# A change to a kernel

A Trainium2 kernel in raw Bass. Each change is traced through the code before it is run; then its result is given, and at the end why.

## The inputs

From the reference program:

~~~python
D_MODEL = 2048
BATCH = 1
SEQ = 256
DEPTH = 1
DEC_BATCH = 8
DEC_SEQ = 8
PAST_LEN = 2048
PAGE_SIZE = 128
HEAD_DIM = 128
CONV_WIDTH = (D_MODEL * 3) // 8
POOL_WIDTH = D_MODEL // 4
CHUNK_WIDTH = D_MODEL - CONV_WIDTH - POOL_WIDTH
CONV_K = 3
CHUNK = 128
N_CHUNK_HEADS = CHUNK_WIDTH // HEAD_DIM
POOL_WINDOWS = (2, 4, 8, 16)
N_POOL_GROUPS = len(POOL_WINDOWS)
POOL_GROUP_DIM = POOL_WIDTH // N_POOL_GROUPS
POOL_BUF = max(POOL_WINDOWS) - 1
IN_WIDTH = 3 * CONV_WIDTH + 2 * CHUNK_WIDTH + POOL_WIDTH
N_EXPERT_GROUPS = 4
EXPERTS_PER_GROUP = 4
N_EXPERTS = N_EXPERT_GROUPS * EXPERTS_PER_GROUP
TOP_K_EXPERT = 2
D_EXPERT = D_MODEL // 4
ALPHA = (2 * DEPTH) ** 0.25
BETA = (8 * DEPTH) ** -0.25
LN_EPS = 1e-5
kernel_name = "hybrid_conv_chunkmlp_pool_hmoe_step"
_drawn_inputs = setup_inputs
def setup_inputs(seed: int = 0) -> dict:
    key = jax.random.key(seed)
    ks = jax.random.split(key, 26)
    f = jnp.float32
    nrm = lambda k, s: jax.random.normal(k, s, f)
    return {
        "x_prompt": nrm(ks[0], (BATCH, SEQ, D_MODEL)),
        "x_sample": nrm(ks[1], (DEC_BATCH, DEC_SEQ, D_MODEL)),
        "state_conv": nrm(ks[2], (DEPTH, DEC_BATCH, CONV_K - 1, CONV_WIDTH)),
        "state_pool": nrm(ks[3], (DEPTH, DEC_BATCH, POOL_BUF, POOL_WIDTH)),
        "w_in": nrm(ks[4], (DEPTH, D_MODEL, IN_WIDTH)) * D_MODEL ** -0.5,
        "conv_w": nrm(ks[5], (DEPTH, CONV_K, CONV_WIDTH)) * CONV_K ** -0.5,
        "sgu_ln_g": 1.0 + 0.1 * nrm(ks[6], (DEPTH, CHUNK_WIDTH)),
        "sgu_ln_b": 0.01 * nrm(ks[7], (DEPTH, CHUNK_WIDTH)),
        "sgu_w": nrm(ks[8], (DEPTH, N_CHUNK_HEADS, CHUNK, CHUNK)) * CHUNK ** -0.5,
        "sgu_b": 1.0 + 0.1 * nrm(ks[9], (DEPTH, N_CHUNK_HEADS, CHUNK)),
        "pool_w": nrm(ks[10], (DEPTH, N_POOL_GROUPS, POOL_GROUP_DIM, POOL_GROUP_DIM)) * POOL_GROUP_DIM ** -0.5,
        "pool_scale": 1.0 + 0.1 * nrm(ks[11], (DEPTH, POOL_WIDTH)),
        "w_out": nrm(ks[12], (DEPTH, D_MODEL, D_MODEL)) * (D_MODEL ** -0.5 * BETA),
        "ln1_g": 1.0 + 0.1 * nrm(ks[13], (DEPTH, D_MODEL)),
        "ln1_b": 0.01 * nrm(ks[14], (DEPTH, D_MODEL)),
        "router_group_w": nrm(ks[15], (DEPTH, D_MODEL, N_EXPERT_GROUPS)) * D_MODEL ** -0.5,
        "router_group_b": 0.01 * nrm(ks[16], (DEPTH, N_EXPERT_GROUPS)),
        "router_expert_w": nrm(ks[17], (DEPTH, D_MODEL, N_EXPERTS)) * D_MODEL ** -0.5,
        "router_expert_b": 0.01 * nrm(ks[18], (DEPTH, N_EXPERTS)),
        "expert_w_gate": nrm(ks[19], (DEPTH, N_EXPERTS, D_MODEL, D_EXPERT)) * D_MODEL ** -0.5,
        "expert_w_up": nrm(ks[20], (DEPTH, N_EXPERTS, D_MODEL, D_EXPERT)) * D_MODEL ** -0.5,
        "expert_w_down": nrm(ks[21], (DEPTH, N_EXPERTS, D_EXPERT, D_MODEL)) * (D_EXPERT ** -0.5 * BETA),
        "ln2_g": 1.0 + 0.1 * nrm(ks[22], (DEPTH, D_MODEL)),
        "ln2_b": 0.01 * nrm(ks[23], (DEPTH, D_MODEL)),
    }
def setup_inputs(seed=0):
    import zlib
    import numpy as np
    out = dict(_drawn_inputs(seed))
    spreads = {}
    factors = {'sgu_ln_b': 5.804,
     'ln1_b': 3.563,
     'router_group_b': 8.0,
     'router_expert_b': 14.886,
     'ln2_b': 5.779}
    for name, (base, spread) in spreads.items():
        noise = np.random.default_rng([zlib.crc32(name.encode()), seed]).standard_normal(out[name].shape)
        drawn = base * np.exp(spread * noise) if base else spread * noise
        out[name] = __import__('jax').numpy.asarray(drawn.astype(out[name].dtype))
    for name, factor in factors.items():
        out[name] = (out[name] * factor).astype(out[name].dtype)
    return out
~~~

## The kernel

This version passes the check below. Parts that the changes do not touch are left out, as marked.

~~~python
import concourse.bass as bass
from concourse import mybir
FP32 = mybir.dt.float32
F32R = mybir.dt.float32r
INT32 = mybir.dt.int32
ALU = mybir.AluOpType
ACT = mybir.ActivationFunctionType
AXX = mybir.AxisListType.X
P = 128
ALPHA = 2 ** 0.25
EPS = 1e-5
class Tally:
    def __init__(self, sem):
        self.sem, self.value, self.base, self.per = sem, 0, 0, None
    def inc(self, instruction):
        instruction.then_inc(self.sem, 1)
        self.value = self.value + 1
        self.base += 1
        return self.value
    def enter(self, turn, per):
        self.start, self.per = self.base, per
        self.value = self.base + turn * per
    def leave(self, turns):
        assert self.base - self.start == self.per, (self.base - self.start, self.per)
        self.base = self.value = self.start + self.per * turns
def hybrid_trunk_kernel(nc, x_prompt, x_sample, state_conv, state_pool, w_in, conv_w, sgu_ln_g,
# ... lines 27 to 30 left out
    D = x_prompt.shape[2]
    SEQ = x_prompt.shape[1]
    NB, NT = x_sample.shape[0:2]
    NTOK = SEQ + NB * NT
    TILES = [(0, P), (P, P), (SEQ, NTOK - SEQ)]
    KT = D // P
    CONV = state_conv.shape[3]
    POOL = state_pool.shape[3]
    CHW = D - CONV - POOL
    CT, HT, PT = CONV // P, CHW // P, POOL // P
    PBUF = state_pool.shape[2]
    WINDOWS = (2, 4, 8, 16)
    NG, NE = rg_w.shape[2], re_w.shape[2]
    EG = NE // NG
    F = w_gate.shape[3]
    FT = F // P
    GW = 2 * P
    CK = 8
    CH = CK * GW
    RING = 3
    G_P, G_V, G_U, G_H, G_C, G_B, G_O = 0, 2, 5, 8, 11, 14, 17
    G_END = G_O + D // GW
    CHUNKS1 = 2 * G_END
# ... lines 54 to 59 left out
    USE = {name: n for n, name in enumerate(uses)}
    USE_O = len(uses)
    USE_R = USE_O + 2 * (G_END - G_O)
    uses = ["bias"] + [f"r{i}{q}" for i in range(3) for q in range(4)] + ["lgT", "lg", "pos"]
    USE.update({name: USE_R + n for n, name in enumerate(uses)})
    USE_E = USE_R + len(uses)
    C = 80
    ROUNDS = -(-NTOK // C)
    STEPS = ROUNDS * NE
    ECH = 12
    LEAD = 6
    BIG = 4096.0
    KB = 1024
    base = (nc.sbuf_base + 63) // 64 * 64
    def at(name, offset, shape, dt=FP32):
        return nc.alloc_sbuf_tensor_at(name, shape, dt, offset=base + offset, align_bytes=4)
    RAW0 = 0
    RING_HI = RAW0 + 6 * 8 * KB
    RING_LO = RING_HI + 24 * KB
    TOK0 = RING_LO + 24 * KB
    XA = TOK0 + 24 * KB
    XT_B = KT * NTOK * 4
    YT_HI0, YT_LO0 = XA + 2 * XT_B, XA + 3 * XT_B
    MISC = XA + 4 * XT_B
    raw = [at(f"raw{s}", RAW0 + s * 8 * KB, [P, CH]) for s in range(6)]
    w_hi = [at(f"w_hi{s}", RING_HI + s * 8 * KB, [P, CH], F32R) for s in range(RING)]
    w_lo = [at(f"w_lo{s}", RING_LO + s * 8 * KB, [P, CH], F32R) for s in range(RING)]
    tok = at("tok", TOK0, [P, 3, D])
    brow = at("brow", TOK0, [P, 3, D])[64:65, 2, 0:HT * P].rearrange("p (h c) -> p h c", h=HT)
    xT_hi = at("xT_hi", XA, [P, KT, NTOK], F32R)
    xT_lo = at("xT_lo", XA + XT_B, [P, KT, NTOK], F32R)
    yT_hi = at("yT_hi", YT_HI0, [P, KT, NTOK], F32R)
    yT_lo = at("yT_lo", YT_LO0, [P, KT, NTOK], F32R)
    ROW = NTOK * 4
    T0 = RAW0 + 24 * KB
    ZW = 2 + SEQ + NB * (2 + NT)
    PW = PBUF + SEQ + NB * (PBUF + NT)
    zext = at("zext", T0, [P, CT, ZW])
# ... lines 98 to 122 left out
    par_nat = at("par_nat", PX1 + CT * (2 * NB + 2 + 2 * NB) * 4, [3 * CT + PT, P])
    lng = at("lng", XA, [P, D])
    lnb = at("lnb", XA + 8 * KB, [P, D])
    mixT = [at(f"mixT{s}", XA + 16 * KB + s * 2 * ROW, [P, 2, NTOK]) for s in range(3)]
    tmp = at("tmp", MISC, [P, PT, NTOK])
    CO = MISC + PT * ROW
    ident = at("ident", CO, [P, P])
    before = at("before", CO + 512, [P, P])
# ... lines 131 to 134 left out
    vstats = at("vstats", CO + 2208, [P, 3, 2, 6])
    vmv = at("vmv", CO + 2352, [P, 3, 2])
    vstd = at("vstd", CO + 2376, [P, 3])
    vrstd = at("vrstd", CO + 2388, [P, 3])
    rcount_i = at("rcount_i", CO + 2400, [P, 16], INT32)
    slots_i = at("slots_i", CO + 1536, [P, P], INT32)
    xstats = at("xstats", MISC, [P, 3, 8, 6])
    rg_nat = at("rg_nat", XA + 24064, [P, KT, NG])
    re_nat = at("re_nat", XA + 24320, [P, KT, NE])
    rw = at("rw", XA + 25344, [P, KT, NG + NE])
    rbias = at("rbias", XA + 26624, [1, NG + NE])
    x1T = at("x1T", XA + 26720, [P, KT, NTOK])
    rbias_all = at("rbias_all", XA + 48384, [1, NG + NE])
    yout = at("yout", XA + 16 * KB, [P, D])
    onehot = at("onehot", XA + 47232, [P, 3, C])
    xg = at("xg", XA + 48 * KB, [P, D])
    xgT_hi = at("xgT_hi", XA + 56 * KB, [P, KT, C], F32R)
    xgT_lo = at("xgT_lo", XA + 64 * KB, [P, KT, C], F32R)
    aT_hi = at("aT_hi", XA + 72 * KB, [P, FT, C], F32R)
    aT_lo = at("aT_lo", XA + 74 * KB, [P, FT, C], F32R)
    silu = at("silu", XA + 76 * KB, [P, F])
    a_sb = at("a_sb", XA + 78 * KB, [P, F])
    lgT = at("lgT", XA + 78 * KB, [NG + NE, 3 * P])
    yrows = [at(f"yrows{i}", RAW0 + 16 * KB * i, [P, 2, D]) for i in range(3)]
    small = [MISC + 576]
    def little(name, shape, dt=FP32):
        n = 4
        for d in shape[1:]:
            n *= d
        t = at(name, small[0], shape, dt)
        small[0] += n
        assert small[0] <= CO
        return t
    logits = little("logits", [P, 3, NG + NE])
    rank = little("rank", [P, 3, STEPS])
    facts = little("facts", [P, 3, NE, 3])
    token_i = little("token_i", [P, 2, 3], INT32)
    token = little("token", [P, 2, 3])
    earlier = little("earlier", [P, 4, 4])
    LG = NG + 1
    most_of = little("most_of", [P, 3 * LG])
    expd = little("expd", [P, 3, NG + NE])
    beaten = at("beaten", XA + 16 * KB, [P, 3 * LG, 4, 8])
    place_in = little("place_in", [P, 3, NG + NE])
    group_of = little("group_of", [P, 3, NG])
    mask = little("mask", [P, 3, NE])
    second = little("second", [P, 3, NE])
    gsum = little("gsum", [P, 3])
    esum = little("esum", [P, 3])
    gb_nat = little("gb_nat", [P, 2, KT])
    norm_bias = little("norm_bias", [P, 3])
    count_max = little("count_max", [P, 1])
    gather_row = little("gather_row", [P, 1], INT32)
    result_rows = little("result_rows", [P, STEPS], INT32)
    result_row = little("result_row", [P, 1], INT32)
    gates = little("gates", [P, STEPS])
    fullest = little("fullest", [P, 2], INT32)
    ps = nc.alloc_psum_tensor("ps", [P, 8, 512], FP32)
    S = nc.alloc_semaphore
    act_step = S("act_step")
    raw_full = [S(f"raw_full{s}") for s in range(6)]
    hi_ready, lo_ready = S("hi_ready"), S("lo_ready")
    w_used = S("w_used")
    x_in = [S(f"x_in{i}") for i in range(3)]
    pool_const = S("pool_const")
    par_in = S("par_in")
    sgu_in = S("sgu_in")
    state_in = S("state_in")
    tb_full = [S(f"tb_full{b}") for b in range(2)]
    tb_free = [S(f"tb_free{b}") for b in range(2)]
    xhi_ready = S("xhi_ready")
    pair_free = [S(f"pair_free{k}") for k in range(3)]
    dve_step = S("dve_step")
# ... lines 208 to 212 left out
    copy_out = S("copy_out")
    sp_turns, pool_turns = S("sp_turns"), S("pool_turns")
    rw_in = S("rw_in")
    gb_nat_in = S("gb_nat_in")
# ... lines 217 to 223 left out
    lgT_pad, lgT_ready, logits_ready = S("lgT_pad"), S("lgT_ready"), S("logits_ready")
# ... lines 225 to 230 left out
    gathered, scattered = S("gathered"), S("scattered")
# ... lines 232 to 238 left out
    ln2_in = S("ln2_in")
# ... lines 240 to 243 left out
    fin_ready = [S(f"fin_ready{i}") for i in range(3)]
    y_out = S("y_out")
    x1_dram = nc.dram_tensor("x1_rows", (NTOK, D), FP32).ap()
    y_dram = nc.dram_tensor("result_rows_dram", (2 * NTOK, D), FP32).ap()
    def tb(n):
        return n % 2, n // 2 + 1
    def wait_read(eng, *names):
        for name in names:
            b, full = tb(USE[name])
            eng.wait_ge(tb_free[b], full)
    def wait_group_read(eng, g):
        eng.wait_ge(pair_free[g % 3], g // 3 + 1)
    win_v = w_in[0].rearrange("(p t) n -> p t n", t=KT)
    wout_v = w_out[0].rearrange("(j p) n -> p j n", p=P)
    COL_P, COL_V = 3 * CONV + 2 * CHW, 3 * CONV + CHW
    x_tiles = [x_prompt[0, 0:P, :], x_prompt[0, P:SEQ, :], x_sample.rearrange("b t d -> (b t) d")]
    HALF_O = (1, 0)
    def wait_alone(eng, sem, value, turns):
        eng.wait_ge(sem, value)
        eng.sem_inc(turns, 1)
    def small_inputs(sp):
# ... lines 265 to 274 left out
        for b in range(NB):
            sp.dma_start(wsb_nat[NT * b:NT * (b + 1), :, NT * b:NT * (b + 1)],
                          sgu_w[0][:, 0:NT, 0:NT].rearrange("h t s -> t h s")).then_inc(sgu_in, 16)
        sp.dma_start(sg_g[:, :], sgu_ln_g[0:1, :].to_broadcast([P, CHW])).then_inc(gb_in, 16)
        sp.dma_start(sg_b[:, :], sgu_ln_b[0:1, :].to_broadcast([P, CHW])).then_inc(gb_in, 16)
        sp.dma_start(new_pool_sample[0][:, 0:PBUF - NT, :], state_pool[0][:, NT:PBUF, :])\
           .then_inc(copy_out, 16)
    def sp_program(sp):
        def load_x(i):
            m = TILES[i][1]
            sp.dma_start(tok[0:m, i, :], x_tiles[i]).then_inc(x_in[i], 16)
        load_x(0)
        load_x(1)
        for c in range(4):
# ... lines 289 to 292 left out
            if c >= RING:
                sp.wait_ge(lo_ready, c - RING + 1)
            g, h = c // 2, c % 2
            sp.dma_start(raw[c % 3][:, :].rearrange("p (t n) -> p t n", t=CK),
                         win_v[:, CK * h:CK * h + CK, COL_P + GW * g:COL_P + GW * (g + 1)])\
              .then_inc(raw_full[c % 3], 16)
        with sp.Fori(0, 5) as s:
            for i in range(6):
                c = 2 * G_V + 6 * s + i
                wait_alone(sp, lo_ready, c - RING + 1, sp_turns)
                k = (2 * G_V + i) % 3
                col = COL_V - CONV * s + GW * (i // 2)
                sp.dma_start(raw[k][:, :].rearrange("p (t n) -> p t n", t=CK),
                             win_v[:, CK * (i % 2):CK * (i % 2) + CK, bass.ds(col, GW)])\
                  .then_inc(raw_full[k], 16)
        def out_chunk(c, k, h, col):
            wait_alone(sp, lo_ready, c - RING + 1, sp_turns)
            sp.dma_start(raw[k][:, :].rearrange("p (t n) -> p t n", t=CK),
                         wout_v[:, CK * h:CK * h + CK, col]).then_inc(raw_full[k], 16)
        with sp.Fori(0, 2) as s:
            for i in range(6):
# ... lines 314 to 338 left out
    def group_products(pe, g, acts, halves, turn=0, turns_at=0, wait_half=None):
# ... lines 340 to 343 left out
        for n in range(2):
            if n and wait_half:
                pe.wait_ge(*wait_half)
            k = (2 * g + n) % 3
            pe.wait_ge(lo_ready, 2 * g + n + 1 + turn * (2 * turns_at))
            wh = w_hi[k][:, :].rearrange("p (t n) -> p t n", t=CK)
            wl = w_lo[k][:, :].rearrange("p (t n) -> p t n", t=CK)
# ... lines 351 to 360 left out
    def pe_mixer(pe):
        def bank_of(n, add=0):
            b, full = tb(n)
            if n >= 2:
                pe.wait_ge(tb_free[b], full - 1 + add)
            return b, ps[:, TB0 + b, :]
        pe.wait_ge(pool_const, 6)
# ... lines 368 to 375 left out
        X, Y = (xT_hi, xT_lo), (yT_hi, yT_lo)
# ... lines 377 to 481 left out
    def split_hi(act, c, turn=0, per=0):
        k = c % 3
        act.wait_ge(raw_full[k], 16 * (c // 3 + 1) + turn * (16 * per // 3))
        if c >= RING:
            act.wait_ge(w_used, c - RING + 1 + turn * per)
        act.activation(w_hi[k][:, :], raw[k][:, :], ACT.Copy).then_inc(hi_ready, 1)
    def split_lo(dve, c, turn=0, per=0):
        k = c % 3
        dve.wait_ge(hi_ready, c + 1 + turn * per)
        dve.tensor_tensor(w_lo[k][:, :], raw[k][:, :], w_hi[k][:, :].bitcast(FP32), ALU.subtract)\
           .then_inc(lo_ready, 1)
    def act_mixer(act):
        def copy_use(name, out, in_of):
            b, full = tb(USE[name])
            act.wait_ge(tb_full[b], full)
            act.activation(out, in_of(ps[:, TB0 + b, :]), ACT.Copy).then_inc(tb_free[b], 1)
        def copy_group(g, out):
            pair = g % 3
            act.wait_ge(w_used, 2 * g + 2)
            act.activation(out, ps[:, 2 * pair:2 * pair + 2, 0:NTOK], ACT.Copy)\
               .then_inc(pair_free[pair], 1)
        def y_hi(first, n):
            act.activation(yT_hi[:, first:first + n, :], tmp[:, 0:n, :], ACT.Copy).then_inc(yhi_ready, 1)
        for i, (t0, m) in enumerate(TILES):
            for q in range(4):
# ... lines 507 to 513 left out
        def sample_new(g2, width, hist):
            return g2.rearrange("p j (b t) -> p j b t", b=NB)[:, :, :, hist:hist + NT]
        for g in range(G_O + 1):
# ... lines 517 to 519 left out
            if g in (1, 2):
# ... lines 521 to 529 left out
                for f in range(2):
                    out = pext[:, 2 * k + f, PBUF + SEQ:PW].rearrange("p (b t) -> p b t", b=NB)
                    last = act.activation(out[:, :, PBUF:PBUF + NT],
                                          ps[:, 2 * k + f, SEQ:NTOK].rearrange("p (b t) -> p b t", b=NB),
                                          ACT.Copy)
                    last.then_inc(pair_free[k] if f else act_step, 1)
            if g == 2:
                copy_use("par", parT[:, :], lambda bank: bank[:, 0:3 * CT + PT])
                for j in range(PT):
# ... lines 539 to 541 left out
                    act.activation(out[:, :, 0:PBUF],
                                   ps[:, TB0 + b, P * j:P * j + NB * PBUF].rearrange("p (b t) -> p b t", b=NB),
                                   ACT.Copy).then_inc(tb_free[b] if j == PT - 1 else act_step, 1)
                copy_use("sconv", zstate[:, :, :],
                         lambda bank: bank[:, 0:CT * 2 * NB].rearrange("p (j c) -> p j c", j=CT))
# ... lines 547 to 566 left out
            if g == 6:
# ... lines 568 to 570 left out
                act.wait_ge(var_ready, 1)
                act.activation(vrstd[:, :], vstd[:, :], ACT.Sqrt).then_inc(std_ready, 1)
            if g == 7:
                act.wait_ge(vn_ready, 3)
# ... lines 575 to 588 left out
            if g == 17:
# ... lines 590 to 595 left out
                act.dma_start(new_conv_sample[0].rearrange("b r c -> (b r) c"), z_out[2:2 + 2 * NB, :])\
                   .then_inc(small_out, 16)
                act.dma_start(lng[:, :], ln1_g[0:1, :].to_broadcast([P, D])).then_inc(gb_in, 16)
                act.dma_start(lnb[:, :], ln1_b[0:1, :].to_broadcast([P, D])).then_inc(gb_in, 16)
                act.dma_start(rg_nat[:, :, :], rg_w[0].rearrange("(p t) n -> p t n", t=KT)).then_inc(rw_in, 16)
                act.dma_start(re_nat[:, :, :], re_w[0].rearrange("(p t) n -> p t n", t=KT)).then_inc(rw_in, 16)
                act.dma_start(rbias[:, 0:NG], rg_b[0:1, :]).then_inc(rw_in, 16)
                act.dma_start(rbias[:, NG:NG + NE], re_b[0:1, :]).then_inc(rw_in, 16)
        def copy_out_group(k, turn=0):
            g = G_O + k
            pair = g % 3
            act.wait_ge(w_used, 2 * g + 2 + 6 * turn)
            if k >= 3 or not isinstance(turn, int):
                b, full = tb(USE_O + 2 * k + 1)
                act.wait_ge(tb_full[b], full - 3 + 3 * turn)
            act.activation(mixT[k % 3][:, :, :], ps[:, 2 * pair:2 * pair + 2, 0:NTOK], ACT.Copy)\
               .then_inc(pair_free[pair], 1)
# ... lines 613 to 621 left out
        act.wait_ge(var_ready, 2)
        act.activation(vrstd[:, :], vstd[:, :], ACT.Sqrt).then_inc(std_ready, 1)
    def dve_mixer(dve):
        steps = Tally(dve_step)
        def link(instruction):
            dve.wait_ge(dve_step, steps.inc(instruction))
        def y_lo(first, n, count):
            dve.wait_ge(yhi_ready, count)
            dve.tensor_tensor(yT_lo[:, first:first + n, :], tmp[:, 0:n, :],
                              yT_hi[:, first:first + n, :].bitcast(FP32), ALU.subtract)\
               .then_inc(ylo_ready, 1)
            dve.wait_ge(ylo_ready, count)
        def norm_scale():
            dve.tensor_scalar(vstd[:, :], vmv[:, :, 1], EPS, None, ALU.add).then_inc(var_ready, 1)
        link(dve.memset(pext[:, :, :], 0.0))
        link(dve.memset(vmv[:, :, :], 1.0))
# ... lines 638 to 649 left out
        def samples(t, j, hist):
            return t[:, j, hist + SEQ:].rearrange("p (b t) -> p b t", b=NB)
        def new(t):
            return t[:, SEQ:NTOK].rearrange("p (b t) -> p b t", b=NB)
        for g in range(G_O + 2):
# ... lines 655 to 694 left out
            if g == 6:
# ... lines 696 to 704 left out
                for i, (t0, m) in enumerate(TILES):
# ... lines 706 to 708 left out
                    dve.scalar_tensor_tensor(out=vtok[0:m, i, :], in0=vtok[0:m, i, :],
                                             scalar=vrstd[0:m, i:i + 1], in1=sg_b[0:m, :],
                                             op0=ALU.mult, op1=ALU.add).then_inc(vn_ready, 1)
            if g in (7, 8, 9):
                k, pair = g - 7, (g - 2) % 3
# ... lines 714 to 765 left out
        def residual(k, turn=0):
# ... lines 767 to 771 left out
            dve.scalar_tensor_tensor(out=tok[:, 0:2, col], in0=tok[:, 0:2, col], scalar=ALPHA,
                                     in1=ps[:, TB0 + b, :].rearrange("p (i c) -> p i c", i=2),
                                     op0=ALU.mult, op1=ALU.add).then_inc(tb_free[b], 1)
            b2, full2 = tb(n + 1)
            dve.wait_ge(tb_full[b2], full2 + 3 * turn)
# ... lines 777 to 795 left out
        gain = gb_nat[:, 0, :].unsqueeze(2)
        dve.tensor_tensor(rw[:, :, 0:NG], rg_nat[:, :, :], gain.to_broadcast([P, KT, NG]), ALU.mult)\
           .then_inc(rw_ready, 1)
        dve.tensor_tensor(rw[:, :, NG:NG + NE], re_nat[:, :, :], gain.to_broadcast([P, KT, NE]), ALU.mult)\
           .then_inc(rw_ready, 1)
        dve.wait_ge(pool_const, 16)
        steps.inc(dve.tensor_copy(facts[:, :, :, 0], token[:, 0, :].unsqueeze(2).to_broadcast([P, 3, NE])))
        residual(6)
        residual(7)
        dve.wait_ge(dve_step, steps.value)
        for i, (t0, m) in enumerate(TILES):
            link(dve.bn_aggr(vmv[0:m, i, :], xstats[0:m, i, :, :].rearrange("p a b -> p (a b)")))
        norm_scale()
        dve.wait_ge(std_ready, 2)
        link(dve.reciprocal(vrstd[:, :], vrstd[:, :]))
        dve.scalar_tensor_tensor(out=norm_bias[:, :], in0=vmv[:, :, 0], scalar=-1.0, in1=vrstd[:, :],
                                 op0=ALU.mult, op1=ALU.mult).then_inc(norm_ready, 1)
        return steps, link
    RAW_BASE = [0, 0, 0]
    for c in range(CHUNKS1):
        RAW_BASE[c % 3] += 1
    def raw_slot(j):
        k = (j + 3) % 6
        return k, RAW_BASE[k] if k < 3 else 0
    HALVES, HRING, HC = 2 * ECH, 2 * RING, CH // 2
    def half(ring, m):
        k = (2 * CHUNKS1 + m) % HRING
        return ring[k // 2][:, HC * (k % 2):HC * (k % 2 + 1)]
    def x_use(n, q):
        b, full = tb(USE_E + q)
        return b, full + 2 * n
    def each_expert(eng, r, step):
        with eng.Fori(0, NE - 1) as e:
            step(r * NE + e, e, False)
        step(r * NE + NE - 1, NE - 1, True)
    def each_round(eng, one_round):
        one_round(0)
        eng.wait_ge(facts_ready, 1)
        most = eng.value_load(fullest[0:1, 0:1], min_val=0, max_val=NTOK)
        with eng.Fori(1, ROUNDS) as r:
            with eng.If(most > r * C):
                one_round(r)
    gate_v = w_gate[0].rearrange("e (p t) f -> p e t f", t=KT)
    up_v = w_up[0].rearrange("e (p t) f -> p e t f", t=KT)
    down_v = w_down[0].rearrange("e (j p) d -> p e j d", p=P)
    FH = F // 2
    def sp_expert(sp, n, e, first):
        one = bass.ds(e, 1)
        for j in range(ECH):
            k, base_ = raw_slot(j)
            if first and j == 3:
                sp.wait_ge(lo_ready, CHUNKS1)
            if first and j == 6:
                for i, (t0, m) in enumerate(TILES):
                    sp.wait_ge(x1_ready[i], 1)
                    sp.dma_start(x1_dram[t0:t0 + m, :], tok[0:m, i, :]).then_inc(x1_stored, 16)
            wait_alone(sp, lo_ready, CHUNKS1 - 10 + 2 * j + n * HALVES, sp_turns)
            if j < 4:
                dst, src = raw[k][:, :].rearrange("p (t f) -> p t f", t=4), gate_v[:, one, 4 * j:4 * j + 4, :]
            elif j < 8:
                h, t = (j - 4) // 2, 8 * (j % 2)
                dst = raw[k][:, :].rearrange("p (t f) -> p t f", t=8)
                src = up_v[:, one, t:t + 8, FH * h:FH * (h + 1)]
            else:
                dst, src = raw[k][:, :].rearrange("p (j d) -> p j d", j=1), down_v[:, one, j - 8:j - 7, :]
            sp.dma_start(dst, src.rearrange("p e t f -> p (e t) f")).then_inc(raw_full[k], 16)
    def sp_experts(sp):
        sp.wait_ge(ylo_ready, 7)
        sp.wait_ge(small_out, 16 * (4 + NB))
        sp_expert(sp, 0, 0, True)
        with sp.Fori(1, NE) as e:
            sp_expert(sp, e, e, False)
        sp.wait_ge(facts_ready, 1)
        most = sp.value_load(fullest[0:1, 0:1], min_val=0, max_val=NTOK)
        with sp.Fori(1, ROUNDS) as r:
            with sp.If(most > r * C):
                with sp.Fori(0, NE) as e:
                    sp_expert(sp, r * NE + e, e, False)
    def sp_finish(sp):
        sp.dma_start(lng[:, :], ln2_g[0:1, :].to_broadcast([P, D])).then_inc(ln2_in, 16)
        sp.dma_start(lnb[:, :], ln2_b[0:1, :].to_broadcast([P, D])).then_inc(ln2_in, 16)
        sp.wait_ge(experts_done, 1)
        for i, (t0, m) in enumerate(TILES):
            for w in range(2):
                sp.dma_start(yrows[i][0:m, w, :], y_dram.rearrange("(t w) d -> t w d", w=2)[t0:t0 + m, w, :])\
                  .then_inc(fin_in[i][w], 16)
        y_tiles = [y_prompt[0, 0:P, :], y_prompt[0, P:SEQ, :], y_sample.rearrange("b t d -> (b t) d")]
        for i, (t0, m) in enumerate(TILES):
            sp.wait_ge(fin_ready[i], 1)
            sp.dma_start(y_tiles[i], tok[0:m, i, :]).then_inc(y_out, 16)
        sp.wait_ge(y_out, 16 * 3)
        sp.wait_ge(copy_out, 16)
        sp.wait_ge(small_out, 16 * (4 + NB))
    def pool_experts(pool):
        pool.wait_ge(ylo_ready, 7)
        for k, src in enumerate((ln1_g, ln1_b)):
            pool.dma_start(gb_nat[:, k, :], src[0].rearrange("(p t) -> p t", t=KT)).then_inc(gb_nat_in, 16)
        for k in range(2):
# ... lines 894 to 899 left out
        for k in range(2):
            pool.tensor_copy(token[:, k, :], token_i[:, k, :]).then_inc(pool_const, 1)
        pool.wait_ge(w_used, CHUNKS1)
        pool.memset(xg[:, :], 0.0).then_inc(xg_zero, 1)
        pool.wait_ge(xg_zero, 1)
# ... lines 905 to 907 left out
        for i in (0, 2):
            m = TILES[i][1]
            pool.wait_ge(xg_ready[i], 1)
            pool.tensor_tensor(tok[0:m, i, :], tok[0:m, i, :], lnb[0:m, :], ALU.add).then_inc(x1_ready[i], 1)
        pool.wait_ge(x1_stored, 16 * 3)
        def gather(n):
            wait_alone(pool, rows_ready, n + 1, pool_turns)
            pool.indirect_dma_start(
                out=xg[0:C, :], out_offset=None, in_=x1_dram,
                in_offset=bass.IndirectOffsetOnAxis(ap=gather_row[0:C, 0:1], axis=0),
                bounds_check=NTOK - 1, oob_is_err=False).then_inc(gathered, 16)
        def step(n, e, last):
            if not last:
                gather(n + 1)
            if not (isinstance(n, int) and n == 0):
                wait_alone(pool, scattered, 16 * n, pool_turns)
                pool.sem_inc(yout_free, 1)
# ... lines 925 to 934 left out
        def one_round(r):
            gather(r * NE)
            step(r * NE, 0, False)
            with pool.Fori(1, NE - 1) as e:
                step(r * NE + e, e, False)
            step(r * NE + NE - 1, NE - 1, True)
        each_round(pool, one_round)
        pool.sem_inc(experts_done, 1)
    def pool_finish(pool):
        for w in range(2):
            pool.wait_ge(fin_in[2][w], 16)
        m = TILES[2][1]
        pool.tensor_tensor(yrows[2][0:m, 0, :], yrows[2][0:m, 0, :], yrows[2][0:m, 1, :], ALU.add)\
            .then_inc(fin_pair, 1)
        for i in range(2):
            pool.wait_ge(fin_gain, i + 1)
            pool.tensor_tensor(tok[:, i, :], tok[:, i, :], lnb[:, :], ALU.add).then_inc(fin_ready[i], 1)
    COUNTS = 5
    def pe_router(pe):
        pe.wait_ge(rw_in, 16 * 4)
        pe.wait_ge(gb_nat_in, 16 * 2)
        b, full = tb(USE["bias"])
        pe.wait_ge(tb_free[b], full - 1)
        for w, col, n in ((rg_nat, 0, NG), (re_nat, NG, NE)):
            out = ps[0:1, TB0 + b, col:col + n]
            for kt in range(KT):
                pe.matmul(out, gb_nat[:, 1, kt:kt + 1], w[:, kt, :], start=(kt == 0), stop=False)
            last = pe.matmul(out, ones[0:1, 0:1], rbias[:, col:col + n], start=False, stop=True)
        last.then_inc(tb_full[b], 1)
        for i, (t0, m) in enumerate(TILES):
            pe.wait_ge(t_ready[i], 1)
            for q in range(4):
                b, full = tb(USE[f"r{i}{q}"])
                pe.wait_ge(tb_free[b], full - 1)
                for t in range(4):
                    last = pe.transpose(ps[:, TB0 + b, P * t:P * t + m], tok[0:m, i, 4 * q + t::KT],
                                        ident[0:m, 0:m])
                last.then_inc(tb_full[b], 1)
        pe.wait_ge(rw_ready, 2)
        pe.wait_ge(bias_ready, 1)
        wait_read(pe, "r22", "r23")
        b, full = tb(USE["lgT"])
        out = ps[0:NG + NE, TB0 + b, 0:NTOK]
        for kt in range(KT):
            pe.matmul(out, rw[:, kt, :], x1T[:, kt, :], start=(kt == 0), stop=False)
        for i, (t0, m) in enumerate(TILES):
            last = pe.matmul(out[:, t0:t0 + m], rbias_all[:, :], ones[0:1, 0:m], start=False, stop=(i == 2))
        last.then_inc(tb_full[b], 1)
        b, full = tb(USE["lg"])
        pe.wait_ge(lgT_ready, 1)
        pe.wait_ge(lgT_pad, 1)
        for i in range(3):
            last = pe.transpose(ps[:, TB0 + b, (NG + NE) * i:(NG + NE) * (i + 1)], lgT[:, P * i:P * (i + 1)],
                                ident[0:NG + NE, 0:NG + NE])
        last.then_inc(tb_full[b], 1)
        pe.wait_ge(mask_ready, 1)
        b, full = tb(USE["pos"])
        pe.wait_ge(tb_free[b], full - 1)
        for i, (t0, m) in enumerate(TILES):
            out = ps[:, TB0 + b, NE * i:NE * (i + 1)]
            for i2 in range(i):
                pe.matmul(out, ones[:, :], mask[:, i2, :], start=(i2 == 0), stop=False)
            last = pe.matmul(out, before[0:m, :], mask[0:m, i, :], start=(i == 0), stop=True)
        last.then_inc(tb_full[b], 1)
        out = ps[:, COUNTS, 0:NE]
        for i, (t0, m) in enumerate(TILES):
            last = pe.matmul(out, ones[0:m, :], mask[0:m, i, :], start=(i == 0), stop=(i == 2))
        last.then_inc(counted, 1)
    GATE, UP, DOWN = 0, 1, 2
    HALF = (UP, GATE)
    def pe_experts(pe):
        def slots(n, e):
            pe.wait_ge(onehot_ready, n + 1)
            for i, (t0, m) in enumerate(TILES):
                fact = facts[0:m, i, e, :] if isinstance(e, int) else \
                    facts[0:m, i, bass.ds(e, 1), :].rearrange("p a b -> p (a b)")
                last = pe.matmul(ps[0:C, UP, 0:3], onehot[0:m, i, :], fact, start=(i == 0), stop=(i == 2))
            last.then_inc(slots_made, 1)
        def tokens(n, q):
            b, full = x_use(n, q)
            if q == 0:
                pe.wait_ge(gathered, 16 * n + 16)
            pe.wait_ge(tb_free[b], full - 1)
            for t in range(4):
                last = pe.transpose(ps[:, TB0 + b, C * t:C * (t + 1)], xg[0:C, 4 * q + t::KT],
                                    ident[0:C, 0:C])
            last.then_inc(tb_full[b], 1)
        def split_product(out, x, w, start, stop):
            pe.matmul(out, x[0], w[0], start=start, stop=False)
            pe.matmul(out, x[1], w[0], start=False, stop=False)
            return pe.matmul(out, x[0], w[1], start=False, stop=stop)
        def step(n, e, last_step):
            for m in range(HALVES):
                j, part = m // 2, m % 2
                pe.wait_ge(lo_ready, CHUNKS1 + m + 1 + n * HALVES)
                if j < 4:
                    b, full = x_use(n, j)
# ... lines 1032 to 1076 left out
        def one_round(r):
            n = r * NE
            slots(n, 0)
            for q in range(4):
                tokens(n, q)
            each_expert(pe, r, step)
        each_round(pe, one_round)
    def act_router(act):
        act.wait_ge(norm_ready, 1)
        act.activation(tok[:, 1, :], tok[:, 1, :], ACT.Identity, bias=norm_bias[:, 1:2],
                       scale=vrstd[:, 1:2]).then_inc(t_ready[1], 1)
        b, full = tb(USE["bias"])
        act.wait_ge(tb_full[b], full)
# ... lines 1090 to 1092 left out
        expert_hi(act, 0, 0)
        for i, (t0, m) in enumerate(TILES):
            for q in range(4):
                b, full = tb(USE[f"r{i}{q}"])
# ... lines 1097 to 1105 left out
        act.wait_ge(tb_free[b], full)
        act.sem_inc(lgT_ready, 1)
        b, full = tb(USE["lg"])
        act.wait_ge(tb_full[b], full)
        act.copy(logits[:, :, :].rearrange("p i n -> p (i n)"), ps[:, TB0 + b, 0:3 * (NG + NE)])\
           .then_inc(tb_free[b], 1)
        act.wait_ge(tb_free[b], full)
        act.sem_inc(logits_ready, 1)
        act.wait_ge(gexp_in, 1)
        act.activation(expd[:, :, :], expd[:, :, :], ACT.Exp).then_inc(gexp_out, 1)
    def expert_hi(act, n, m):
        j, ahead = m // 2 % ECH, m // HALVES
        s, base_ = raw_slot(j)
        act.wait_ge(raw_full[s], 16 * (base_ + j // 6 + 1 + 2 * ahead) + n * 32)
        back = CHUNKS1 - RING + 1 + m // 2 if isinstance(n, int) and n == 0 and m < HRING else \
            CHUNKS1 + m + 1 - HRING
        act.wait_ge(w_used, back + n * HALVES)
        act.copy(half(w_hi, m), raw[s][:, HC * (m % 2):HC * (m % 2 + 1)]).then_inc(hi_ready, 1)
    def act_experts(act):
        act.sem_inc(y_read, 1)
        def tokens_hi(n, q):
            b, full = x_use(n, q)
            act.wait_ge(tb_full[b], full)
            act.copy(xgT_hi[:, 4 * q:4 * q + 4, :],
                           ps[:, TB0 + b, 0:4 * C].rearrange("p (t c) -> p t c", t=4))\
               .then_inc(xg_hi_ready, 1)
        def step(n, e, last_step):
            for m in range(LEAD, HALVES + (0 if last_step else LEAD)):
                expert_hi(act, n, m)
                if m == 9:
                    act.wait_ge(w_used, CHUNKS1 + 8 + n * HALVES)
                    act.activation(silu[0:C, :], ps[0:C, GATE, :], ACT.Silu).then_inc(silu_ready, 1)
                if m in (15, 19):
                    h = (m - 15) // 4
                    act.wait_ge(aT_full, 2 * n + h + 1)
                    act.copy(aT_hi[:, 2 * h:2 * h + 2, :],
                                   ps[:, HALF[h], 0:2 * C].rearrange("p (t c) -> p t c", t=2)).then_inc(aT_hi_ready, 1)
                if m in (19, 21, 23, 25) and not last_step:
                    tokens_hi(n + 1, (m - 19) // 2)
            act.wait_ge(w_used, CHUNKS1 + HALVES + n * HALVES)
            act.wait_ge(yout_free, n + 1)
            for q in range(2):
# ... lines 1148 to 1150 left out
        def one_round(r):
            if not isinstance(r, int):
                for m in range(LEAD):
                    expert_hi(act, r * NE, m)
            for q in range(4):
                tokens_hi(r * NE, q)
            each_expert(act, r, step)
        each_round(act, one_round)
    def act_finish(act):
        for i in range(3):
            act.wait_ge(fin_var, i + 1)
            act.activation(vrstd[:, i:i + 1], vstd[:, i:i + 1], ACT.Sqrt).then_inc(fin_std, 1)
            if i < 2:
                act.wait_ge(fin_scale, i + 1)
                act.activation(tok[:, i, :], tok[:, i, :], ACT.Identity, bias=norm_bias[:, i:i + 1],
                               scale=vrstd[:, i:i + 1]).then_inc(fin_norm, 1)
    def dve_router(dve, steps, link):
        for i in (0, 2):
# ... lines 1169 to 1179 left out
        dve.wait_ge(xg_ready[1], 1)
        dve.tensor_tensor(tok[:, 1, :], tok[:, 1, :], lnb[:, :], ALU.add).then_inc(x1_ready[1], 1)
        for m in range(1, LEAD):
            expert_lo(dve, 0, m)
        def tt(out, a, b, op):
            link(dve.tensor_tensor(out, a, b, op))
# ... lines 1186 to 1192 left out
        SH = [P, 3 * LG, 4, 4]
# ... lines 1194 to 1201 left out
        def by(t):
            return t.rearrange("p i (g j) -> p i g j", g=NG)
# ... lines 1204 to 1212 left out
        steps.inc(dve.tensor_tensor(facts[:, :, :, 1], second[:, :, :],
                                    token[:, 1, :].unsqueeze(2).to_broadcast([P, 3, NE]), ALU.add))
        dve.wait_ge(gexp_out, 1)
        steps.inc(dve.tensor_reduce(gsum[:, :], expd[:, :, 0:NG], AXX, ALU.add))
        tt(expd[:, :, NG:NG + NE], expd[:, :, NG:NG + NE], mask[:, :, :], ALU.mult)
        link(dve.tensor_reduce(esum[:, :], expd[:, :, NG:NG + NE], AXX, ALU.add))
        tt(esum[:, :], esum[:, :], gsum[:, :], ALU.mult)
        link(dve.reciprocal(esum[:, :], esum[:, :]))
        tt(facts[:, :, :, 2], expd[:, :, NG:NG + NE],
           esum[:, :].unsqueeze(2).to_broadcast([P, 3, NE]), ALU.mult)
        b, full = tb(USE["pos"])
        dve.wait_ge(tb_full[b], full)
        dve.scalar_tensor_tensor(
            out=rank[:, :, 0:NE], in0=ps[:, TB0 + b, 0:3 * NE].rearrange("p (i e) -> p i e", i=3),
            scalar=1.0, in1=mask[:, :, :], op0=ALU.add, op1=ALU.mult).then_inc(tb_free[b], 1)
        dve.wait_ge(tb_free[b], full)
    def dve_more_rounds(dve, steps, link):
        for r in range(1, ROUNDS):
            link(dve.tensor_scalar(rank[:, :, NE * r:NE * (r + 1)], rank[:, :, 0:NE],
                                   -float(C * r), None, ALU.add))
        dve.wait_ge(counted, 1)
        link(dve.tensor_reduce(count_max[:, :], ps[:, COUNTS, 0:NE], AXX, ALU.max))
        link(dve.tensor_copy(fullest[:, 0:1], count_max[:, :]))
        dve.sem_inc(facts_ready, 1)
    def expert_lo(dve, n, m):
        s, _ = raw_slot(m // 2 % ECH)
        dve.wait_ge(hi_ready, CHUNKS1 + m + 1 + n * HALVES)
        dve.tensor_tensor(half(w_lo, m), raw[s][:, HC * (m % 2):HC * (m % 2 + 1)],
                          half(w_hi, m).bitcast(FP32), ALU.subtract).then_inc(lo_ready, 1)
    def dve_experts(dve, steps, link):
        def place(n):
            dve.tensor_tensor(onehot[:, :, :], slots[:, 0:C].unsqueeze(1).to_broadcast([P, 3, C]),
                              rank[:, :, bass.ds(n, 1)].to_broadcast([P, 3, C]), ALU.is_equal)\
               .then_inc(onehot_ready, 1)
        def rows(n):
            dve.wait_ge(slots_made, n + 1)
            dve.tensor_scalar(gather_row[0:C, :], ps[0:C, UP, 0:1], BIG, None, ALU.add)
            dve.tensor_scalar(result_rows[0:C, bass.ds(n, 1)], ps[0:C, UP, 1:2], BIG, None, ALU.add)
            dve.tensor_copy(gates[0:C, bass.ds(n, 1)], ps[0:C, UP, 2:3]).then_inc(rows_ready, 1)
        def tokens_lo(n, q):
            b, full = x_use(n, q)
            dve.wait_ge(xg_hi_ready, 4 * n + q + 1)
            dve.tensor_tensor(xgT_lo[:, 4 * q:4 * q + 4, :],
                              ps[:, TB0 + b, 0:4 * C].rearrange("p (t c) -> p t c", t=4),
                              xgT_hi[:, 4 * q:4 * q + 4, :].bitcast(FP32), ALU.subtract)\
               .then_inc(tb_free[b], 1)
        def step(n, e, last_step):
            if not last_step:
                place(n + 1)
            for m in range(LEAD, HALVES + (0 if last_step else LEAD)):
                expert_lo(dve, n, m)
                if m == 7 and not last_step:
                    rows(n + 1)
                if m in (13, 17):
                    h = (m - 13) // 4
                    col = slice(FH * h, FH * (h + 1))
                    dve.wait_ge(w_used, CHUNKS1 + 12 + 4 * h + n * HALVES)
                    if h == 0:
                        dve.wait_ge(silu_ready, n + 1)
# ... lines 1272 to 1284 left out
        def one_round(r):
            n = r * NE
            place(n)
            rows(n)
            if isinstance(r, int):
                dve_more_rounds(dve, steps, link)
            if not isinstance(r, int):
                for m in range(LEAD):
                    expert_lo(dve, n, m)
            for q in range(4):
                tokens_lo(n, q)
            each_expert(dve, r, step)
        each_round(dve, one_round)
    def dve_finish(dve):
        steps = Tally(fin_step)
        def link(instruction):
            dve.wait_ge(fin_step, steps.inc(instruction))
        def add_first(i):
            m = TILES[i][1]
            if i < 2:
                dve.wait_ge(fin_in[i][0], 16)
            else:
                dve.wait_ge(fin_pair, 1)
            link(dve.scalar_tensor_tensor(out=tok[0:m, i, :], in0=tok[0:m, i, :], scalar=ALPHA,
                                          in1=yrows[i][0:m, 0, :], op0=ALU.mult, op1=ALU.add))
        dve.wait_ge(ln2_in, 32)
        add_first(0)
        for i, (t0, m) in enumerate(TILES):
            x = tok[0:m, i, :]
            if i < 2:
                dve.wait_ge(fin_in[i][1], 16)
                link(dve.tensor_tensor(x, x, yrows[i][:, 1, :], ALU.add))
            if 1 <= i:
                dve.wait_ge(fin_norm, i)
                dve.tensor_tensor(tok[:, i - 1, :], tok[:, i - 1, :], lng[:, :], ALU.mult)\
                   .then_inc(fin_gain, 1)
            for q in range(4):
                steps.inc(dve.bn_stats(xstats[0:m, i, q, :], tok[0:m, i, 512 * q:512 * (q + 1)]))
            dve.wait_ge(fin_step, steps.value)
            link(dve.bn_aggr(vmv[0:m, i, :], xstats[0:m, i, 0:4, :].rearrange("p a b -> p (a b)")))
            dve.tensor_scalar(vstd[:, i:i + 1], vmv[:, i, 1:2], EPS, None, ALU.add).then_inc(fin_var, 1)
            if i < 2:
                add_first(i + 1)
            else:
                link(dve.scalar_tensor_tensor(out=x, in0=x, scalar=vmv[0:m, i, 0:1], in1=lng[0:m, :],
                                              op0=ALU.subtract, op1=ALU.mult))
            dve.wait_ge(fin_std, i + 1)
            link(dve.reciprocal(vrstd[:, i:i + 1], vrstd[:, i:i + 1]))
            if i < 2:
                dve.scalar_tensor_tensor(out=norm_bias[:, i:i + 1], in0=vmv[:, i, 0:1], scalar=-1.0,
                                         in1=vrstd[:, i:i + 1], op0=ALU.mult, op1=ALU.mult)\
                   .then_inc(fin_scale, 1)
            else:
                dve.scalar_tensor_tensor(out=x, in0=x, scalar=vrstd[0:m, i:i + 1], in1=lnb[0:m, :],
                                         op0=ALU.mult, op1=ALU.add).then_inc(fin_ready[i], 1)
    with nc.Block() as block:
        @block.sync
        def _(sp):
            sp_program(sp)
            sp_experts(sp)
            sp_finish(sp)
        @block.gpsimd
        def _(pool):
            pool_program(pool)
            pool_experts(pool)
            pool_finish(pool)
        @block.scalar
        def _(act):
            act_mixer(act)
            act_router(act)
            act_experts(act)
            act_finish(act)
        @block.tensor
        def _(pe):
            pe_mixer(pe)
            pe_router(pe)
            pe_experts(pe)
        @block.vector
        def _(dve):
            steps, link = dve_mixer(dve)
            dve_router(dve, steps, link)
            dve_experts(dve, steps, link)
            dve_finish(dve)
_INS = ["x_prompt", "x_sample", "state_conv", "state_pool", "w_in", "conv_w", "sgu_ln_g", "sgu_ln_b",
# ... lines 1369 to 1371 left out
def kernel(**inputs):
# ... lines 1373 to 1378 left out
    for name in _INS:
        a = np.ascontiguousarray(inputs[name])
        arrays[f"in_{name}"] = a
        args.append(nc.dram_tensor(f"in_{name}", a.shape, mb.dt.from_np(a.dtype),
# ... lines 1383 to 1385 left out
    depth, _, rows, conv = inputs["state_conv"].shape
# ... lines 1387 to 1390 left out
    for i, shape in enumerate(outs):
        args.append(nc.dram_tensor(f"out_{i}", shape, mb.dt.float32, kind="ExternalOutput").ap())
# ... lines 1393 to 1396 left out
~~~

## The check

Each version is built for the chip and then run in the instruction-level simulator with its race detector on. The run must end, and the outputs must be finite and agree with the reference within bounds. A version can fail by a data race, a semaphore race, a deadlock, NaN or inf, wrong values, a read of memory that it has not written, or a refusal by the build. The simulator fills memory that was never written with NaN and refuses most reads of bytes that still belong to an earlier tile. The race detector takes semaphore waits and drains, with what follows from them, as order. Queue order serves between TensorE's matmuls and transposes, except in the row-tile case below; on another engine it does not order a compute instruction's write after an earlier compute instruction's read, whatever the distance. It also counts as data races, when nothing orders them, two engines on one PSUM bank and 32-partition quadrant, reads included; two matmuls from different row tiles of one tiling mode into one bank and quadrant; and two Pool instructions in which different Q7 cores both read or both write the same 16 partitions, the cores being counted from each operand's start partition. A wait on an engine's compute instruction covers its earlier compute instructions. Most reads of SBUF or PSUM bytes last written under another tensor's name are refused, padding included.

## Change 1, to the kernel above

~~~diff
--- before.py
+++ after.py
@@ -82,6 +82,7 @@
     YT_HI0, YT_LO0 = XA + 2 * XT_B, XA + 3 * XT_B
     MISC = XA + 4 * XT_B
     raw = [at(f"raw{s}", RAW0 + s * 8 * KB, [P, CH]) for s in range(6)]
+    raw += [at(f"raw{6 + s}", XA + offset, [P, CH]) for s, offset in enumerate((0, 8 * KB, 32256))]
     w_hi = [at(f"w_hi{s}", RING_HI + s * 8 * KB, [P, CH], F32R) for s in range(RING)]
     w_lo = [at(f"w_lo{s}", RING_LO + s * 8 * KB, [P, CH], F32R) for s in range(RING)]
     tok = at("tok", TOK0, [P, 3, D])
@@ -146,7 +147,8 @@
     x1T = at("x1T", XA + 26720, [P, KT, NTOK])
     rbias_all = at("rbias_all", XA + 48384, [1, NG + NE])
     yout = at("yout", XA + 16 * KB, [P, D])
-    onehot = at("onehot", XA + 47232, [P, 3, C])
+    ln2g = at("ln2g", XA + 24064, [P, D])
+    ln2b = at("ln2b", XA + 40448, [P, D])
     xg = at("xg", XA + 48 * KB, [P, D])
     xgT_hi = at("xgT_hi", XA + 56 * KB, [P, KT, C], F32R)
     xgT_lo = at("xgT_lo", XA + 64 * KB, [P, KT, C], F32R)
@@ -184,6 +186,7 @@
     gb_nat = little("gb_nat", [P, 2, KT])
     norm_bias = little("norm_bias", [P, 3])
     count_max = little("count_max", [P, 1])
+    onehot = little("onehot", [P, 3, C])
     gather_row = little("gather_row", [P, 1], INT32)
     result_rows = little("result_rows", [P, STEPS], INT32)
     result_row = little("result_row", [P, 1], INT32)
@@ -192,7 +195,7 @@
     ps = nc.alloc_psum_tensor("ps", [P, 8, 512], FP32)
     S = nc.alloc_semaphore
     act_step = S("act_step")
-    raw_full = [S(f"raw_full{s}") for s in range(6)]
+    raw_full = [S(f"raw_full{s}") for s in range(9)]
     hi_ready, lo_ready = S("hi_ready"), S("lo_ready")
     w_used = S("w_used")
     x_in = [S(f"x_in{i}") for i in range(3)]
@@ -815,8 +818,8 @@
     for c in range(CHUNKS1):
         RAW_BASE[c % 3] += 1
     def raw_slot(j):
-        k = (j + 3) % 6
-        return k, RAW_BASE[k] if k < 3 else 0
+        k = (3, 4, 5, 0, 1, 2, 3, 4, 5, 6, 7, 8)[j]
+        return k, RAW_BASE[k] if k < 3 else 0, 2 if 3 <= k < 6 else 1, 1 if j >= 6 and k < 6 else 0
     HALVES, HRING, HC = 2 * ECH, 2 * RING, CH // 2
     def half(ring, m):
         k = (2 * CHUNKS1 + m) % HRING
@@ -842,14 +845,17 @@
     def sp_expert(sp, n, e, first):
         one = bass.ds(e, 1)
         for j in range(ECH):
-            k, base_ = raw_slot(j)
+            k, _, fills, _ = raw_slot(j)
             if first and j == 3:
                 sp.wait_ge(lo_ready, CHUNKS1)
             if first and j == 6:
                 for i, (t0, m) in enumerate(TILES):
                     sp.wait_ge(x1_ready[i], 1)
                     sp.dma_start(x1_dram[t0:t0 + m, :], tok[0:m, i, :]).then_inc(x1_stored, 16)
-            wait_alone(sp, lo_ready, CHUNKS1 - 10 + 2 * j + n * HALVES, sp_turns)
+            if first and j == 11:
+                sp.wait_ge(lgT_ready, 1)
+            back = ECH // fills
+            wait_alone(sp, lo_ready, CHUNKS1 + 2 + 2 * (j - back) + n * HALVES, sp_turns)
             if j < 4:
                 dst, src = raw[k][:, :].rearrange("p (t f) -> p t f", t=4), gate_v[:, one, 4 * j:4 * j + 4, :]
             elif j < 8:
@@ -872,8 +878,8 @@
                 with sp.Fori(0, NE) as e:
                     sp_expert(sp, r * NE + e, e, False)
     def sp_finish(sp):
-        sp.dma_start(lng[:, :], ln2_g[0:1, :].to_broadcast([P, D])).then_inc(ln2_in, 16)
-        sp.dma_start(lnb[:, :], ln2_b[0:1, :].to_broadcast([P, D])).then_inc(ln2_in, 16)
+        sp.dma_start(ln2g[:, :], ln2_g[0:1, :].to_broadcast([P, D])).then_inc(ln2_in, 16)
+        sp.dma_start(ln2b[:, :], ln2_b[0:1, :].to_broadcast([P, D])).then_inc(ln2_in, 16)
         sp.wait_ge(experts_done, 1)
         for i, (t0, m) in enumerate(TILES):
             for w in range(2):
@@ -946,9 +952,10 @@
         m = TILES[2][1]
         pool.tensor_tensor(yrows[2][0:m, 0, :], yrows[2][0:m, 0, :], yrows[2][0:m, 1, :], ALU.add)\
             .then_inc(fin_pair, 1)
+        pool.wait_ge(ln2_in, 32)
         for i in range(2):
             pool.wait_ge(fin_gain, i + 1)
-            pool.tensor_tensor(tok[:, i, :], tok[:, i, :], lnb[:, :], ALU.add).then_inc(fin_ready[i], 1)
+            pool.tensor_tensor(tok[:, i, :], tok[:, i, :], ln2b[:, :], ALU.add).then_inc(fin_ready[i], 1)
     COUNTS = 5
     def pe_router(pe):
         pe.wait_ge(rw_in, 16 * 4)
@@ -1115,8 +1122,8 @@
         act.activation(expd[:, :, :], expd[:, :, :], ACT.Exp).then_inc(gexp_out, 1)
     def expert_hi(act, n, m):
         j, ahead = m // 2 % ECH, m // HALVES
-        s, base_ = raw_slot(j)
-        act.wait_ge(raw_full[s], 16 * (base_ + j // 6 + 1 + 2 * ahead) + n * 32)
+        s, before_, fills, again = raw_slot(j)
+        act.wait_ge(raw_full[s], 16 * (before_ + again + 1 + fills * ahead) + n * (16 * fills))
         back = CHUNKS1 - RING + 1 + m // 2 if isinstance(n, int) and n == 0 and m < HRING else \
             CHUNKS1 + m + 1 - HRING
         act.wait_ge(w_used, back + n * HALVES)
@@ -1235,7 +1242,7 @@
         link(dve.tensor_copy(fullest[:, 0:1], count_max[:, :]))
         dve.sem_inc(facts_ready, 1)
     def expert_lo(dve, n, m):
-        s, _ = raw_slot(m // 2 % ECH)
+        s = raw_slot(m // 2 % ECH)[0]
         dve.wait_ge(hi_ready, CHUNKS1 + m + 1 + n * HALVES)
         dve.tensor_tensor(half(w_lo, m), raw[s][:, HC * (m % 2):HC * (m % 2 + 1)],
                           half(w_hi, m).bitcast(FP32), ALU.subtract).then_inc(lo_ready, 1)
@@ -1316,7 +1323,7 @@
                 link(dve.tensor_tensor(x, x, yrows[i][:, 1, :], ALU.add))
             if 1 <= i:
                 dve.wait_ge(fin_norm, i)
-                dve.tensor_tensor(tok[:, i - 1, :], tok[:, i - 1, :], lng[:, :], ALU.mult)\
+                dve.tensor_tensor(tok[:, i - 1, :], tok[:, i - 1, :], ln2g[:, :], ALU.mult)\
                    .then_inc(fin_gain, 1)
             for q in range(4):
                 steps.inc(dve.bn_stats(xstats[0:m, i, q, :], tok[0:m, i, 512 * q:512 * (q + 1)]))
@@ -1326,7 +1333,7 @@
             if i < 2:
                 add_first(i + 1)
             else:
-                link(dve.scalar_tensor_tensor(out=x, in0=x, scalar=vmv[0:m, i, 0:1], in1=lng[0:m, :],
+                link(dve.scalar_tensor_tensor(out=x, in0=x, scalar=vmv[0:m, i, 0:1], in1=ln2g[0:m, :],
                                               op0=ALU.subtract, op1=ALU.mult))
             dve.wait_ge(fin_std, i + 1)
             link(dve.reciprocal(vrstd[:, i:i + 1], vrstd[:, i:i + 1]))
@@ -1335,7 +1342,7 @@
                                          in1=vrstd[:, i:i + 1], op0=ALU.mult, op1=ALU.mult)\
                    .then_inc(fin_scale, 1)
             else:
-                dve.scalar_tensor_tensor(out=x, in0=x, scalar=vrstd[0:m, i:i + 1], in1=lnb[0:m, :],
+                dve.scalar_tensor_tensor(out=x, in0=x, scalar=vrstd[0:m, i:i + 1], in1=ln2b[0:m, :],
                                          op0=ALU.mult, op1=ALU.add).then_inc(fin_ready[i], 1)
     with nc.Block() as block:
         @block.sync
~~~

### Trace

1. Hunks in order.
- `raw` gains slots 6, 7, 8 at XA+0, XA+8192 and XA+32256, 8192 bytes each.
- `onehot` leaves XA+47232; `ln2g` appears at XA+24064 and `ln2b` at XA+40448.
- `onehot` becomes a `little` tensor, 960 bytes, between `count_max` and `gather_row`.
- `raw_full` grows to nine semaphores.
- `raw_slot` returns slot, base, fills per expert, and an "again" flag.
- `sp_expert` uses a new wait distance and an extra `lgT_ready` wait at first j == 11.
- `sp_finish` loads into `ln2g`, `ln2b`.
- `pool_finish` waits on `ln2_in` and adds `ln2b`.
- `expert_hi` has new wait values; `expert_lo` only unpacks the slot.
- `dve_finish` reads `ln2g`, `ln2b` in three places.

2. Space in `little`. ROUNDS = ceil(320/80) = 4, so STEPS = 64. Bytes: logits 240, rank 768, facts 576, token_i 24, token 24, earlier 64, most_of 60, expd 240, place_in 240, group_of 48, mask 192, second 192, gsum 12, esum 12, gb_nat 128, norm_bias 12, count_max 4, onehot 960, gather_row 4, result_rows 256, result_row 4, gates 256, fullest 8. The sum is 4324. Starting at MISC+576 it ends at MISC+4900, and CO is MISC + 4·1280 = MISC+5120. The assertion `small[0] <= CO` holds. `xstats` is 3·8·6·4 = 576 bytes and ends where `little` starts. `onehot` lies over the old `tmp`, whose last reader precedes the router; `place` writes it on DVE before PE reads it.

3. Slot counts. Slots per j: 3,4,5,0,1,2,3,4,5,6,7,8. For slot 3, n = 0: j=0 waits 16·1, j=6 waits 16·2, and m=24 (j=0, ahead=1) waits 16·3. For n = 1, j=6: 32+32 = 64, the fourth fill. For slot 0, j=3: 16·(RAW_BASE+1)+16n, one fill per expert. For slot 8, j=11: 16+16n. With n = 15 this is 256, the sixteenth fill. `ahead` reaches only j = 0..2 (LEAD = 6 halves), all with fills = 2. The counts agree.

4. Reuse waits on SP. Does a refill wait for the last reader? The lower half of chunk j of expert n is complete at CHUNKS1+2j+2+24n. For j=6 (back 6) the wait is CHUNKS1+2+24n, the end of j=0: right. For j=0, n=1 it is CHUNKS1−10+24 = CHUNKS1+14, the end of j=6 of expert 0: right. For j=9, n=1 it is CHUNKS1−4+24 = CHUNKS1+20, the end of j=9 of expert 0: right. For j=11, n=15 it is CHUNKS1+360, the end of expert 14's j=11. `lo_ready` follows `hi_ready`, so ACT's read is covered too. For n = 0, j=3 the formula gives CHUNKS1−16, but `sp.wait_ge(lo_ready, CHUNKS1)` at j == 3 covers the mixer's last use. No two fills of one slot are in flight together, which suits the Trainium skill's DMA page, where only the full 16 means that the data landed.

5. First use of slots 6 and 7, bytes XA+0..16383, which hold `lng` and `lnb`. The fills at j=9 and 10 come after SP waited on `x1_ready[0..2]` at j == 6. Those increments sit on the adds that read `lnb`, and the partly unseen `lng` multiplies feed those adds through `xg_ready`. Ordered, as far as the printed lines go.

6. First use of slot 8, XA+32256..40447, inside `x1T` (XA+26720..47199). `x1T` is last read by the `lgT` matmuls, whose last one increments `tb_full`. ACT increments `lgT_ready` after `act.wait_ge(tb_free[b], full)` for that bank, and the copy behind it is in left-out lines. The added wait therefore follows those matmuls. Could it form a cycle? The router needs no chunk j=11, and chunks 0 to 10 are already issued, so the wait is met.

7. New parameter tensors against all live expert buffers. `ln2b` is XA+40448..48639. `xg` starts at XA+49152; the old `onehot` has moved; `rbias_all` (XA+48384) and `x1T` are dead after the router. Slot 8 ends at XA+40447, just below. `ln2b` is clear.

8. `ln2g` is XA+24064 to XA+24064+8192 = XA+32256, flush with slot 8 above. Below it is `yout = at("yout", XA + 16 * KB, [P, D])`: XA+16384 to XA+16384+8192 = XA+24576. The ranges overlap by XA+24064..24575, 512 bytes per partition: columns 1920..2047 of `yout` and columns 0..127 of `ln2g`. In the old code the ln2 loads went to XA+0..16383, which ended exactly where `yout` starts.

9. Are the two uses apart in time? SP's last fill for n = 15 waits for CHUNKS1+360 in `lo_ready`, which means that expert 14 is split. SP then waits `facts_ready`, passes any untaken `If`, and issues `sp.dma_start(ln2g[:, :], ...)` at once. `sp.wait_ge(experts_done, 1)` stands after both loads. Expert 15 still has to be multiplied, and its rows written to `yout` after `act.wait_ge(w_used, CHUNKS1 + HALVES + n * HALVES)` and `act.wait_ge(yout_free, n + 1)`. No printed wait there names `ln2_in`; it is waited on only in `dve_finish` and `pool_finish`. If more rounds are taken the same picture occurs at the last expert of the last one.

10. Might `yout` leave columns 1920..2047 unused? The writing lines and the scatter are left out. The result rows are `y_dram` of width D = 2048, and `yrows` and `add_first` read all D columns, so each scatter must supply a full row from `yout` [P, D]. Partitions 0..79 of `ln2g` coincide with the C rows in use. The overlap is real on those partitions.

11. What follows. The DMA write into `ln2g` has no ordering against the last expert's writes of `yout`, nor against the scatter's read of it. The wait on `lo_ready` orders SP only behind weight splits, not behind ACT's evacuation or the Pool scatter. This is an unordered write against write. A later consequence is that DVE's read of `ln2g[:, :]` finds 512 bytes last written under the name `yout`, or the scatter finds bytes of `ln2g`; either comes after the conflicting write itself.

12. Remaining places. `pool.wait_ge(ln2_in, 32)` covers the Pool's new read, and DVE keeps its `dve.wait_ge(ln2_in, 32)`. The nine-slot `raw` leaves `yrows` only over slots 0 to 5 and the rings, after `experts_done`. Operand kinds stay legal: all are SBUF FP32 tensors on the same engines as before.

13. Weighing. The ring arithmetic, space and the two early reuses hold. The `ln2g`/`yout` overlap of 512 bytes is present on every schedule, because no semaphore links the load with the final `yout` accesses. The stale-name read would be the next symptom, behind it in time. The forecast is a data race reported on those bytes.

Verdict before the run: it fails with a data race (chance of passing: 4 in 100).

### Result

The version failed with a data race.

~~~text
RaceCondition: Single-core race (core 0)
WRITE(ln2g_121) without proper synchronization with prior op READ(yout_120) that updates scattered to 240, but this WRITE only waited on scattered >= 224. Both are SDMA packets (numbered per (queue, engine) ring, over the whole run, in the order their producers registered them): prior is packets on SWDGE queue 0 (qPoolDynamic) engines 0,1,2,3,4,5,6,7,8,9,10,11,12,13,14,15 (#32 on engine 0); current is packets on HWDGE queue of SP (qSPDynamicHW) engines 0,1,2,3,4,5,6,7,8,9,10,11,12,13,14,15 (#266 on engine 0): different DMA queues, and nothing but a waited semaphore orders packets across queues [cut]
Prior Instruction I-718 :  PL DMACopy out=[dt.float32@result_rows_dram_set:[[2048, 640], [1, 2048]]] in=[dt.float32@yout_120_set:[[2048, 80], [1, 2048]], dt.int32@result_row_155_set:[[1, 80], [1, 1]], R[Pool_val_639_716]] queue=qPoolDynamic mode=Copy oob_is_err=False cce_op=AluOpType.bypass single_packet=False ant_dge_precooked=False  update:S[scattered]+=16
Current Instruction I-615 :  SP DMACopy out=[dt.float32@ln2g_121_set:[[2048, 128], [1, 2048]]] in=[dt.float32@in_ln2_g_set:[[0, 128], [1, 2048]]] queue=qSPDynamicHW mode=Copy oob_is_err=True cce_op=AluOpType.bypass single_packet=False ant_dge_precooked=True  update:S[ln2_in]+=16
~~~

## Trying a fix

Step 8 found the overlap, steps 9 to 11 the missing order, and the message gives the pair: the write of `ln2g` (XA+24064) meets the last 512 bytes of `yout`, read by the scatter that raises `scattered` to 240, while SP is ordered only behind 224. A repair can separate the bytes; 512 free bytes lie below `xg`.

~~~diff
--- before.py
+++ after.py
@@ -83,5 +83,5 @@
     MISC = XA + 4 * XT_B
     raw = [at(f"raw{s}", RAW0 + s * 8 * KB, [P, CH]) for s in range(6)]
-    raw += [at(f"raw{6 + s}", XA + offset, [P, CH]) for s, offset in enumerate((0, 8 * KB, 32256))]
+    raw += [at(f"raw{6 + s}", XA + offset, [P, CH]) for s, offset in enumerate((0, 8 * KB, 32 * KB))]
     w_hi = [at(f"w_hi{s}", RING_HI + s * 8 * KB, [P, CH], F32R) for s in range(RING)]
     w_lo = [at(f"w_lo{s}", RING_LO + s * 8 * KB, [P, CH], F32R) for s in range(RING)]
@@ -148,6 +148,6 @@
     rbias_all = at("rbias_all", XA + 48384, [1, NG + NE])
     yout = at("yout", XA + 16 * KB, [P, D])
-    ln2g = at("ln2g", XA + 24064, [P, D])
-    ln2b = at("ln2b", XA + 40448, [P, D])
+    ln2g = at("ln2g", XA + 24 * KB, [P, D])
+    ln2b = at("ln2b", XA + 40 * KB, [P, D])
     xg = at("xg", XA + 48 * KB, [P, D])
     xgT_hi = at("xgT_hi", XA + 56 * KB, [P, KT, C], F32R)
~~~

From XA+16384 the tensors now lie flush: `yout` to 24575, `ln2g` to 32767, slot 8 to 40959, `ln2b` to 49151, and `xg` starts at 49152. The early load touches no live expert buffer. Slot 8 stays inside `x1T`, which the `lgT_ready` wait covers; `rbias_all` under `ln2b` is dead by then. A fault in the final normalisation that the race hid, or in left-out lines, is the remaining risk, and looks small. Chance of passing: 91 in 100.

The patched version passed the check.

The run confirms that moving slot 8, `ln2g` and `ln2b` by 512 bytes each removes the race and that no second fault stood behind it in the check; the patched version was not run on a chip. The patch cures the fault: the bytes are apart, no wait is added, and the early `ln2` loads and the nine slots are kept. It gives up only the 512 free bytes below `xg`.

## Why change 1 failed

The rule comes from the message and the Trainium skill's DMA page: the queues do not order DMAs on different queues; a waited completion semaphore does. In the passing kernel the same early loads went to `lng` and `lnb`, XA+0 to XA+16383, which ended where `yout` starts, so no such wait was needed.

A chip would be harmed too (not run): expert 14's rows could take gain values, and expert 15's later `yout` write would likely spoil the gains in partitions 0 to 79.

The trace in hindsight. The forecast was right. Step 8 decided it, with the overlap recounted correctly, and step 9 placed the load before `experts_done`.

Step 12 is false in "only over slots 0 to 5 and the rings": `yrows` takes 3 · 16 KB = 48 KB, exactly slots 0 to 5, and `RING_HI` begins there.

Step 9 looks only at expert 15. The reported pair is one expert earlier, at the fifteenth scatter of round 0. Its CHUNKS1+360 is right for the last fill, yet SP had already waited CHUNKS1+366 at j = 8.

Step 11 is false where it says that the wait on `lo_ready` orders SP only behind weight splits and not behind the Pool scatter: the message credits SP with the first fourteen scatters. How that order arises runs through left-out lines. The fifteenth scatter is not among them.

Steps 5, 6, 10 and 11 rest partly on left-out lines. The patched version keeps the ring counts, the `onehot` move, the slot 6 and 7 reuse and the `lgT_ready` wait before slot 8, which still lies inside `x1T`; its pass settles steps 5 and 6 for the check. The message settles step 10: the scatter reads 80 rows of 2048 columns from `yout`.

To carry over. When a buffer is packed at a literal byte offset beside others, add each neighbour's start and size on both sides, and for any overlap look for a completion wait between the new DMA and the neighbour's last readers and writers, the scatters of the final experts included.
